# Windowed attention: buffer counts for weights and probabilities, and the query column order used by the bias load, mask, query write and output read

A Trainium2 kernel in Tile, reviewed for correctness before it was run.

## The reference

~~~python
import jax, jax.numpy as jnp
from jax import lax
import numpy as np
D_MODEL = 2048
BATCH = 1
SEQ = 256
DEPTH = 2
GRID_W = 64
N_HEADS = 64
HEAD_DIM = D_MODEL // N_HEADS
WIN_H = 8
WIN_W = 16
POOL_WINDOWS = (2, 4, 8, 16)
N_GROUPS = len(POOL_WINDOWS)
GROUP_CH = D_MODEL // N_GROUPS
D_FF = ((8 * D_MODEL + 3 * 256 - 1) // (3 * 256)) * 256
PLE_DIM = 256
N_MIXERS = 2
N_ATTN = (DEPTH + 1) // 2
N_POOL = DEPTH // 2
RMS_EPS = 1e-6
kernel_name = "hybrid_natten_poolformer_encoder"
def rms_norm(x, g):
    xf = x.astype(jnp.float32)
    y = xf * lax.rsqrt(jnp.mean(xf * xf, axis=-1, keepdims=True) + RMS_EPS)
    return (y * g.astype(jnp.float32)).astype(x.dtype)
def neighbourhood_attention(h, w_qkv, b_qkv, w_o, rpb):
    B, S, _ = h.shape
    rows = S // GRID_W
    kh = min(WIN_H, rows)
    qkv = (h @ w_qkv + b_qkv).reshape(B, S, 3, N_HEADS, HEAD_DIM)
    q = qkv[:, :, 0] * (HEAD_DIM ** -0.5)
    k = qkv[:, :, 1]
    v = qkv[:, :, 2]
    qc = jnp.arange(GRID_W)[:, None]
    kc = jnp.arange(GRID_W)[None, :]
    c_start = jnp.clip(qc - WIN_W // 2, 0, GRID_W - WIN_W)
    col_mask = (kc >= c_start) & (kc < c_start + WIN_W)
    dc_idx = jnp.clip(kc - qc, -(WIN_W - 1), WIN_W - 1) + (WIN_W - 1)
    mask = jnp.broadcast_to(col_mask[:, None, :], (GRID_W, kh, GRID_W)).reshape(GRID_W, kh * GRID_W)
    neg = jnp.finfo(jnp.float32).min
    def row_block(r):
        r_start = jnp.clip(r - kh // 2, 0, rows - kh)
        qb = lax.dynamic_slice_in_dim(q, r * GRID_W, GRID_W, axis=1)
        kb = lax.dynamic_slice_in_dim(k, r_start * GRID_W, kh * GRID_W, axis=1)
        vb = lax.dynamic_slice_in_dim(v, r_start * GRID_W, kh * GRID_W, axis=1)
        dr_idx = r_start + jnp.arange(kh) - r + (WIN_H - 1)
        bias = rpb[:, dr_idx[None, :, None], dc_idx[:, None, :]]
        bias = bias.reshape(N_HEADS, GRID_W, kh * GRID_W).astype(jnp.float32)
        s = jnp.einsum('bqhd,bkhd->bhqk', qb, kb).astype(jnp.float32) + bias[None]
        s = jnp.where(mask[None, None], s, neg)
        pr = jax.nn.softmax(s, axis=-1).astype(vb.dtype)
        return jnp.einsum('bhqk,bkhd->bqhd', pr, vb)
    o = lax.map(row_block, jnp.arange(rows))
    o = jnp.transpose(o, (1, 0, 2, 3, 4)).reshape(B, S, N_HEADS * HEAD_DIM)
    return o @ w_o
def multiscale_pool(h, w_pool, scale):
    B, S, D = h.shape
    hf = h.astype(jnp.float32)
    csum = jnp.concatenate([jnp.zeros((B, 1, D), jnp.float32), lax.cumsum(hf, axis=1)], axis=1)
    csum = csum.reshape(B, S + 1, N_GROUPS, GROUP_CH)
    t = jnp.arange(S)
    means = []
    for g, w in enumerate(POOL_WINDOWS):
        lo = jnp.clip(t - w // 2, 0, S)
        hi = jnp.clip(t + w - w // 2, 0, S)
        cnt = (hi - lo).astype(jnp.float32)
        cg = csum[:, :, g]
        seg = jnp.take(cg, hi, axis=1) - jnp.take(cg, lo, axis=1)
        means.append(seg / cnt[None, :, None])
    pooled = jnp.stack(means, axis=2)
    mixed = (pooled - hf.reshape(B, S, N_GROUPS, GROUP_CH)).astype(h.dtype)
    out = jnp.einsum('bsgc,gce->bsge', mixed, w_pool).reshape(B, S, D)
    return out * scale
def swiglu(h, w_gate, w_up, w_down):
    return (jax.nn.silu(h @ w_gate) * (h @ w_up)) @ w_down
def setup_inputs(seed: int = 0) -> dict:
    key = jax.random.key(seed)
    ks = jax.random.split(key, 24)
    f32 = jnp.float32
    nrm = lambda k, shape, s: jax.random.normal(k, shape, f32) * s
    gain = lambda k, shape: 1.0 + 0.01 * jax.random.normal(k, shape, f32)
    return {
        "x": nrm(ks[0], (BATCH, SEQ, D_MODEL), 1.0),
        "p": nrm(ks[1], (DEPTH, BATCH, SEQ, PLE_DIM), 1.0),
        "attn_norm_g": gain(ks[2], (N_ATTN, D_MODEL)),
        "w_qkv": nrm(ks[3], (N_ATTN, D_MODEL, 3 * D_MODEL), D_MODEL ** -0.5),
        "b_qkv": nrm(ks[4], (N_ATTN, 3 * D_MODEL), 0.01),
        "w_o": nrm(ks[5], (N_ATTN, D_MODEL, D_MODEL), D_MODEL ** -0.5),
        "rpb": nrm(ks[6], (N_ATTN, N_HEADS, 2 * WIN_H - 1, 2 * WIN_W - 1), 0.1),
        "pool_norm_g": gain(ks[7], (N_POOL, D_MODEL)),
        "w_pool": nrm(ks[8], (N_POOL, N_GROUPS, GROUP_CH, GROUP_CH), GROUP_CH ** -0.5),
        "pool_scale": 1.0 + 0.1 * jax.random.normal(ks[9], (N_POOL, D_MODEL), f32),
        "ffn_norm_g": gain(ks[10], (DEPTH, D_MODEL)),
        "w_gate": nrm(ks[11], (DEPTH, D_MODEL, D_FF), D_MODEL ** -0.5),
        "w_up": nrm(ks[12], (DEPTH, D_MODEL, D_FF), D_MODEL ** -0.5),
        "w_down": nrm(ks[13], (DEPTH, D_FF, D_MODEL), D_FF ** -0.5),
        "ple_norm_g": gain(ks[14], (DEPTH, D_MODEL)),
        "w_ple_gate": nrm(ks[15], (DEPTH, D_MODEL, D_MODEL), D_MODEL ** -0.5),
        "b_ple_gate": nrm(ks[16], (DEPTH, D_MODEL), 0.01),
        "w_ple_proj": nrm(ks[17], (DEPTH, PLE_DIM, D_MODEL), PLE_DIM ** -0.5),
        "final_norm_g": gain(ks[18], (D_MODEL,)),
    }
def reference(x, p, attn_norm_g, w_qkv, b_qkv, w_o, rpb, pool_norm_g, w_pool, pool_scale,
              ffn_norm_g, w_gate, w_up, w_down, ple_norm_g, w_ple_gate, b_ple_gate,
              w_ple_proj, final_norm_g):
    for i in range(DEPTH):
        j = i // N_MIXERS
        if i % N_MIXERS == 0:
            x = x + neighbourhood_attention(rms_norm(x, attn_norm_g[j]), w_qkv[j], b_qkv[j], w_o[j], rpb[j])
        else:
            x = x + multiscale_pool(rms_norm(x, pool_norm_g[j]), w_pool[j], pool_scale[j])
        x = x + swiglu(rms_norm(x, ffn_norm_g[i]), w_gate[i], w_up[i], w_down[i])
        gate = jax.nn.sigmoid(rms_norm(x, ple_norm_g[i]) @ w_ple_gate[i] + b_ple_gate[i])
        x = x + (p[i] @ w_ple_proj[i]) * gate
    return rms_norm(x, final_norm_g)
_first_inputs = setup_inputs
def setup_inputs(seed=0):
    import zlib
    import numpy as np
    out = dict(_first_inputs(seed))
    spreads = {}
    factors = {'attn_norm_g': 8.0,
     'b_qkv': 5.772,
     'rpb': 2.96,
     'pool_norm_g': 8.0,
     'ffn_norm_g': 6.747,
     'ple_norm_g': 8.0,
     'b_ple_gate': 8.0,
     'final_norm_g': 5.669}
    for name, (base, spread) in spreads.items():
        noise = np.random.default_rng([zlib.crc32(name.encode()), seed]).standard_normal(out[name].shape)
        drawn = base * np.exp(spread * noise) if base else spread * noise
        out[name] = __import__('jax').numpy.asarray(drawn.astype(out[name].dtype))
    for name, factor in factors.items():
        out[name] = (out[name] * factor).astype(out[name].dtype)
    return out
_narrow_inputs = setup_inputs
def setup_inputs(seed=0):
    out = dict(_narrow_inputs(seed))
    wider = {'pool_norm_g': 12.0,
     'ffn_norm_g': 3.3,
     'ple_norm_g': 12.0,
     'w_ple_gate': 3.33,
     'b_ple_gate': 12.0,
     'final_norm_g': 6.38}
    for name, times in wider.items():
        mean = out[name].mean()
        out[name] = (mean + times * (out[name] - mean)).astype(out[name].dtype)
    return out
_drawn_inputs = setup_inputs
def setup_inputs(seed=0):
    import zlib
    import numpy as np
    out = dict(_drawn_inputs(seed))
    spreads = {}
    factors = {'ple_norm_g': 64.0, 'w_ple_gate': 7.333, 'b_ple_gate': 64.0}
    for name, (base, spread) in spreads.items():
        noise = np.random.default_rng([zlib.crc32(name.encode()), seed]).standard_normal(out[name].shape)
        drawn = base * np.exp(spread * noise) if base else spread * noise
        out[name] = __import__('jax').numpy.asarray(drawn.astype(out[name].dtype))
    for name, factor in factors.items():
        out[name] = (out[name] * factor).astype(out[name].dtype)
    return out
~~~

## The kernel before

This version deadlocked:

~~~text
DeadlockException: Deadlock detected!
Tile p_0_3_0_972 (needed by I-973, InstTensorTensor from kernel.py::322) is waiting for a slot of tag 'prob' of pool 'attn3' (bufs=6); all of that tag's slots are held by p_0_0_0_714, p_0_0_1_752, p_0_1_0_800, p_0_1_1_838, p_0_2_0_886, p_0_2_1_924.
Tile ptp_0_0_0_1082 (needed by I-1083, InstMatmult from kernel.py::341) is waiting for a slot of tag 'tp' of pool 'pt' (bufs=2); all of that tag's slots are held by s_0_3_0_963, s_0_3_1_1001.
Tile rb_2_1961 (needed by I-1962, InstDMACopy from kernel.py::251) is waiting for a slot of tag 'rb' of pool 'attn' (bufs=1); all of that tag's slots are held by rb_1_1043.
Tile bm_1_0_0_1618 (needed by I-1619, InstTensorTensor from kernel.py::311) is waiting for a slot of tag 'bm' of pool 'attn2' (bufs=2); all of that tag's slots are held by bm_0_3_0_958, bm_0_3_1_996.
Tile vw_1_1943 (needed by I-1944, InstDMACopy from kernel.py::301) is waiting for a slot of tag 'vw' of pool 'attn' (bufs=1); all of that tag's slots are held by vw_0_1025.
Tile bb_0_0_9907 (needed by I-9908, InstDMACopy from kernel.py::208) is waiting for a slot of tag 'bcast' of pool 'work' (bufs=2); all of that tag's slots are held by vb_2_2510, vb_3_3428.
Tile sum_2_0_2_2294 (needed by I-2295, InstTensorTensor from kernel.py::275) is waiting for a slot of tag 'qk_sum' of pool 'attn2' (bufs=2); all of that tag's slots are held by sum_2_0_0_2276, sum_2_0_1_2285.
[cut]
~~~

~~~python
from contextlib import ExitStack
import concourse.bass as bass
import concourse.tile as tile
from concourse import mybir
from concourse._compat import with_exitstack
from concourse.masks import make_identity
F32 = mybir.dt.float32
F32R = mybir.dt.float32r
AF = mybir.ActivationFunctionType
ALU = mybir.AluOpType
AX = mybir.AxisListType
P = 128
D = 2048
NC = D // 512
KT = D // P
S = 256
D_FF = 5632
NF = D_FF // 512
HALVES = (6, 5)
HD = 32
GRID_W = 64
PLE = 256
EPS = 1e-6
WINDOWS = (2, 4, 8, 16)
KEY_LO = (0, 8, 24, 32)
RUN = 133
NEG = -1.0e30
LOOK = 2
class Weights:
    def __init__(self, tc, ctx, raw_bufs, half_bufs):
        self.nc = tc.nc
        self.raw = ctx.enter_context(tc.tile_pool(name="w_raw", bufs=raw_bufs))
        self.half = ctx.enter_context(tc.tile_pool(name="w_half", bufs=half_bufs))
        self.list, self.at, self.made = [], 0, []
    def add(self, key, src):
        self.list.append((key, src))
    def _make(self):
        key, src = self.list[len(self.made)]
        nk, n = src.shape[1], src.shape[2]
        raw = self.raw.tile([P, 2048], F32, tag="raw", name=f"raw_{len(self.made)}")
        self.nc.sync.dma_start(raw.rearrange("p (k n) -> p k n", n=n), src)
        parts = []
        for h in range(2):
            r = raw[:, h * 1024 : (h + 1) * 1024]
            wh = self.half.tile([P, 1024], F32R, tag="wh", name=f"wh_{len(self.made)}_{h}")
            wl = self.half.tile([P, 1024], F32R, tag="wl", name=f"wl_{len(self.made)}_{h}")
            self.nc.scalar.copy(wh, r)
            self.nc.vector.tensor_tensor(wl, r, wh.bitcast(F32), ALU.subtract)
            parts.append((wh.rearrange("p (k n) -> p k n", n=n), wl.rearrange("p (k n) -> p k n", n=n)))
        self.made.append((key, parts))
    def get(self, key):
        while len(self.made) < min(self.at + 1 + LOOK, len(self.list)):
            self._make()
        k, parts = self.made[self.at]
        assert k == key, (k, key)
        self.made[self.at] = None
        self.at += 1
        return parts
class Side:
    def __init__(self):
        self.q = []
    def add(self, f, after=0):
        self.q.append([after, f])
    def step(self):
        if self.q:
            if self.q[0][0] > 0:
                self.q[0][0] -= 1
            else:
                self.q.pop(0)[1]()
    def drain(self):
        while self.q:
            self.q.pop(0)[1]()
@with_exitstack
def tile_encoder(
    ctx: ExitStack,
    tc: tile.TileContext,
    x, p, attn_g, w_qkv, b_qkv, w_o, rpb, pool_g, w_pool, pool_scale,
    ffn_g, w_gate, w_up, w_down, ple_g, w_ple_gate, b_ple, w_ple_proj, final_g,
    band, inv_cnt, col_mask, out,
):
    nc = tc.nc
    W = Weights(tc, ctx, 4, 4)
    side = Side()
    const = ctx.enter_context(tc.tile_pool(name="const", bufs=1))
    at_pool = ctx.enter_context(tc.tile_pool(name="at_pool", bufs=4))
    small = ctx.enter_context(tc.tile_pool(name="small", bufs=2))
    work = ctx.enter_context(tc.tile_pool(name="work", bufs=2))
    ps = ctx.enter_context(tc.tile_pool(name="ps", bufs=6, space=bass.MemoryType.PSUM))
    pt = ctx.enter_context(tc.tile_pool(name="pt", bufs=2, space=bass.MemoryType.PSUM))
    def acc(name):
        return ps.tile([P, 512], F32, tag="acc", name=name)
    def tmp_ps(name):
        return pt.tile([P, 512], F32, tag="tp", name=name)
    def block(w, k0, nk, c0, n):
        return w[k0 : k0 + nk * P, c0 : c0 + n].rearrange("(k p) n -> p k n", p=P)
    wqkv = w_qkv[0]
    for g in range(4):
        for kind in range(3):
            for kc in range(4):
                W.add(("qkv", g, kind, kc), block(wqkv, kc * 512, 4, kind * D + g * 512, 512))
    for g in range(4):
        for c in range(NC):
            W.add(("wo", g, c), block(w_o[0], g * 512, 4, c * 512, 512))
    def ff_chunks(h):
        return range(0, HALVES[0]) if h == 0 else range(HALVES[0], NF)
    def ff_order(j):
        if j == 0:
            return [(m, kc) for m in (0, 1) for kc in range(3)] + [(0, 3), (1, 3)]
        return [(m, kc) for m in (0, 1) for kc in range(4)]
    def ple_order():
        first = [(c, kc) for c in (0, 1) for kc in range(3)] + [(0, 3), (1, 3)]
        return first + [(c, kc) for c in (2, 3) for kc in range(4)]
    for i in range(2):
        if i == 1:
            for hh in range(2):
                W.add(("proj", 1, hh), block(w_ple_proj[1], 0, 2, hh * 1024, 1024))
            for g in range(4):
                W.add(("pool", g), block(w_pool[0, g], 0, 4, 0, 512))
        for h in range(2):
            for j in ff_chunks(h):
                for m, kc in ff_order(j):
                    W.add(("ff", i, j, m, kc), block((w_gate, w_up)[m][i], kc * 512, 4, j * 512, 512))
            for c in range(NC):
                for j in ff_chunks(h):
                    W.add(("down", i, j, c), block(w_down[i], j * 512, 4, c * 512, 512))
        if i == 0:
            for hh in range(2):
                W.add(("proj", 0, hh), block(w_ple_proj[0], 0, 2, hh * 1024, 1024))
        for c, kc in ple_order():
            W.add(("ple", i, c, kc), block(w_ple_gate[i], kc * 512, 4, c * 512, 512))
    xt = x[0].rearrange("(t p) d -> p t d", p=P)
    xc = []
    for c in range(NC):
        xx = const.tile([P, 2, 512], F32, name=f"x_{c}")
        nc.sync.dma_start(xx, xt[:, :, c * 512 : (c + 1) * 512])
        xc.append(xx)
    rows = const.tile([P, P], F32, name="rows")
    for r0, n, src in (
        (0, 16, attn_g[0]), (16, 16, pool_g[0]), (32, 16, ffn_g[0]), (48, 16, ffn_g[1]),
        (64, 16, ple_g[0]), (80, 16, ple_g[1]), (96, 32, b_qkv[0, 0 : 2 * D]),
    ):
        nc.scalar.dma_start(rows[r0 : r0 + n, :], src.rearrange("(n k) -> n k", k=P))
    ident = const.tile([P, P], F32, name="ident")
    make_identity(nc, ident)
    half_neg = const.tile([P, 2], F32, name="half_neg")
    nc.gpsimd.memset(half_neg, -0.5)
    cols_ps = tmp_ps("cols_ps")
    nc.tensor.transpose(cols_ps[:, :P], rows, ident)
    cols = const.tile([P, P], F32, name="cols")
    nc.vector.tensor_copy(cols, cols_ps[:, :P])
    bq_s = const.tile([P, 16], F32, name="bq_s")
    nc.vector.tensor_scalar_mul(bq_s, cols[:, 96:112], float(HD) ** -0.5)
    def squares(ss, c):
        for t in range(2):
            junk = work.tile([P, 512], F32, tag="junk", name=f"junk_{c}_{t}")
            nc.scalar.activation(junk, xc[c][:, t, :], AF.Square, accum_out=ss[:, t, c : c + 1])
    def new_ss(name):
        return small.tile([P, 2, NC], F32, tag="ss", name=name)
    def finish_rstd(ss, name):
        ms = small.tile([P, 2], F32, tag="ms", name=f"ms_{name}")
        nc.vector.tensor_reduce(ms, ss, AX.X, ALU.add)
        m2 = small.tile([P, 2], F32, tag="m2", name=f"m2_{name}")
        nc.vector.tensor_scalar(m2, ms, 1.0 / D, EPS, ALU.mult, ALU.add)
        rs = small.tile([P, 2], F32, tag="rstd", name=f"rstd_{name}")
        nc.gpsimd.tensor_tensor(rs, m2, half_neg, ALU.pow)
        return rs
    def transposed(src, dst, kk, g0, name):
        tp = tmp_ps(f"tp_{name}_{kk}")
        for q in range(2):
            for t in range(2):
                nc.tensor.transpose(
                    tp[:, q * S + t * P : q * S + (t + 1) * P], src(t)[:, (kk + q) * P : (kk + q + 1) * P], ident
                )
        if g0 is None:
            v = tp.rearrange("p (q s) -> p q s", q=2)
            nc.scalar.copy(dst[:, kk : kk + 2, 0, :], v)
            nc.vector.tensor_tensor(dst[:, kk : kk + 2, 1, :], v, dst[:, kk : kk + 2, 0, :].bitcast(F32), ALU.subtract)
        else:
            for q in range(2):
                v = tp[:, q * S : (q + 1) * S]
                g = cols[:, g0 + kk + q : g0 + kk + q + 1]
                nc.scalar.activation(dst[:, kk + q, 0, :], v, AF.Copy, scale=g)
                nc.vector.scalar_tensor_tensor(
                    dst[:, kk + q, 1, :], v, g, dst[:, kk + q, 0, :].bitcast(F32), ALU.mult, ALU.subtract
                )
    def at_tile(name):
        return at_pool.tile([P, 4, 2, S], F32R, tag="at", name=name)
    def normed(c, gcol, name):
        a = at_tile(f"at_{name}_{c}")
        for kk in (0, 2):
            side.add(lambda kk=kk: transposed(lambda t: xc[c][:, t, :], a, kk, gcol + c * 4, f"{name}_{c}"))
        return a
    def product(accs, a, parts, k_first, k_last, nk=4, c0=0):
        per = nk // 2
        for k in range(nk):
            wh, wl = parts[k // per]
            rh, rl = wh[:, k % per, c0 : c0 + 512], wl[:, k % per, c0 : c0 + 512]
            for t in range(2):
                ah, al = a[:, k, 0, t * P : (t + 1) * P], a[:, k, 1, t * P : (t + 1) * P]
                first, last = k_first and k == 0, k_last and k == nk - 1
                nc.tensor.matmul(accs[t], lhsT=ah, rhs=rh, start=first, stop=False)
                nc.tensor.matmul(accs[t], lhsT=ah, rhs=rl, start=False, stop=False)
                nc.tensor.matmul(accs[t], lhsT=al, rhs=rh, start=False, stop=last)
            if k % per == per - 1:
                side.step()
    def bcast(row, name):
        b = work.tile([P, 512], F32, tag="bcast", name=name)
        nc.gpsimd.dma_start(b, row.partition_broadcast(P))
        return b
    def attention():
        es = ExitStack()
        ap_ = es.enter_context(tc.tile_pool(name="attn", bufs=1))
        ap2 = es.enter_context(tc.tile_pool(name="attn2", bufs=2))
        ap3 = es.enter_context(tc.tile_pool(name="attn3", bufs=6))
        ss = new_ss("ss_attn")
        at = []
        for c in range(NC):
            at.append(normed(c, 0, "attn"))
            side.drain()
        for c in range(NC):
            squares(ss, c)
        rstd = finish_rstd(ss, "attn")
        mask = ap_.tile([P, 2, 32], F32, name="mask")
        nc.scalar.dma_start(mask, col_mask)
        rb_ps = tmp_ps("rstd_bps")
        ones = ap_.tile([P, P], F32, name="ones")
        nc.gpsimd.memset(ones, 1.0)
        for t in range(2):
            dg = ap2.tile([P, P], F32, tag="diag", name=f"diag_{t}")
            nc.vector.tensor_scalar_mul(dg, ident, rstd[:, t : t + 1])
            nc.tensor.matmul(rb_ps[:, t * P : (t + 1) * P], lhsT=ones, rhs=dg, start=True, stop=True)
        rstd_b = ap_.tile([P, S], F32, name="rstd_b")
        nc.vector.tensor_copy(rstd_b, rb_ps[:, :S])
        qz = []
        for f in range(4):
            z = ap_.tile([P, 4, S], F32, name=f"qz_{f}")
            nc.gpsimd.memset(z, 0.0)
            qz.append(z)
        kT = [None] * 4
        rb_tiles, vw_tiles, oT = {}, {}, {}
        def load_bias(g):
            rb = ap_.tile([P, 16, RUN], F32, tag="rb", name=f"rb_{g}")
            for blk in range(2):
                for r in range(4):
                    start = (7 - r) * 31 + 15 - 8 - 8 * blk
                    src = bass.AP(
                        tensor=rpb.tensor, offset=rpb.offset + g * 16 * 465 + start,
                        ap=[[-1, 16], [465, 16], [1, RUN]],
                    )
                    p0 = blk * 64 + r * 16
                    nc.gpsimd.dma_start(rb[p0 : p0 + 16], src)
            rb_tiles[g] = rb
        def qk(g, kind):
            accs = [acc(f"qk_{g}_{kind}_{f}") for f in range(4)]
            for kc in range(4):
                parts = W.get(("qkv", g, kind, kc))
                for k in range(4):
                    wh, wl = parts[k // 2]
                    for f in range(4):
                        first, last = kc == 0 and k == 0, kc == 3 and k == 3
                        cols_ = slice(f * P, (f + 1) * P)
                        nc.tensor.matmul(
                            accs[f], lhsT=wh[:, k % 2, cols_], rhs=at[kc][:, k].rearrange("p a s -> p (a s)"),
                            start=first, stop=False,
                        )
                        nc.tensor.matmul(
                            accs[f][:, :S], lhsT=wl[:, k % 2, cols_], rhs=at[kc][:, k, 0, :], start=False, stop=last
                        )
                    if k % 2 == 1:
                        side.step()
            for f in range(4):
                lo = ap2.tile([P, S], F32, tag="qk_lo", name=f"lo_{g}_{kind}_{f}")
                nc.scalar.copy(lo, accs[f][:, S:])
                sm = ap2.tile([P, S], F32, tag="qk_sum", name=f"sum_{g}_{kind}_{f}")
                nc.vector.tensor_tensor(sm, accs[f][:, :S], lo, ALU.add)
                nc.vector.tensor_tensor(sm, sm, rstd_b, ALU.mult)
                b = g * 4 + f
                if kind == 0:
                    for j in range(4):
                        pr = slice(j * HD, (j + 1) * HD)
                        nc.scalar.activation(
                            qz[f][pr, j, :].rearrange("p (b r c) -> p r b c", b=4, r=4),
                            sm[pr, :].rearrange("p (r b c) -> p r b c", r=4, b=4), AF.Identity, bias=bq_s[pr, b : b + 1], scale=float(HD) ** -0.5
                        )
                else:
                    kt_ = ap_.tile([P, S], F32, tag=f"kT{f}", name=f"kT_{g}_{f}")
                    nc.scalar.activation(kt_, sm, AF.Identity, bias=cols[:, 112 + b : 113 + b])
                    kT[f] = kt_
        def v_proj(g):
            vb = bcast(b_qkv[0, 2 * D + g * 512 : 2 * D + (g + 1) * 512], f"vb_{g}")
            accs = [acc(f"v_{g}_{t}") for t in range(2)]
            for kc in range(4):
                product(accs, at[kc], W.get(("qkv", g, 2, kc)), kc == 0, kc == 3)
            v = ap_.tile([P, 2, 512], F32, tag="v", name=f"v_{g}")
            for t in range(2):
                nc.vector.scalar_tensor_tensor(v[:, t, :], accs[t], rstd[:, t : t + 1], vb, ALU.mult, ALU.add)
            vw = ap_.tile([P, 4, 512], F32, tag="vw", name=f"vw_{g}")
            for b in range(4):
                for r in range(4):
                    s0 = (r % 2) * 64 + KEY_LO[b]
                    nc.gpsimd.dma_start(vw[r * 32 : (r + 1) * 32, b, :], v[s0 : s0 + 32, r // 2, :])
            vw_tiles[g] = vw
        probs = {}
        def scores(g, f, pr):
            rb = rb_tiles[g]
            bm = ap2.tile([P, 4, 4, 32], F32, tag="bm", name=f"bm_{g}_{f}_{pr}")
            off = 8 if pr == 0 else 0
            base = rb[:, f * 4 : f * 4 + 4, off : off + 1]
            for j in range(4):
                w1 = bass.AP(tensor=base.tensor, offset=base.offset + j * RUN, ap=[list(base.ap[0]), [31, 4], [1, 32]])
                nc.gpsimd.tensor_tensor(bm[:, j], w1, mask[:, pr : pr + 1, :].broadcast_to([P, 4, 32]), ALU.add)
            sp = tmp_ps(f"s_{g}_{f}_{pr}")
            for j in range(4):
                for blk in range(2):
                    b = 2 * pr + blk
                    qv = qz[f][:, j, b * 64 : (b + 1) * 64]
                    kv = kT[f].rearrange("p (r c) -> p r c", r=4)[:, :, KEY_LO[b] : KEY_LO[b] + 32]
                    nc.tensor.matmul(
                        sp[blk * 64 : blk * 64 + 64, j * P : (j + 1) * P], lhsT=qv, rhs=kv, start=True, stop=True
                    )
            s = ap3.tile([P, 4, P], F32, tag="prob", name=f"p_{g}_{f}_{pr}")
            nc.vector.tensor_tensor(
                s, sp.rearrange("p (j k) -> p j k", j=4), bm.rearrange("p j a b -> p j (a b)"), ALU.add
            )
            mx = ap2.tile([P, 4], F32, tag="mx", name=f"mx_{g}_{f}_{pr}")
            nc.vector.tensor_reduce(mx, s, AX.X, ALU.max, negate=True)
            sm = ap2.tile([P, 4], F32, tag="sm", name=f"sm_{g}_{f}_{pr}")
            for j in range(4):
                nc.scalar.activation(
                    s[:, j, :], s[:, j, :], AF.Exp, bias=mx[:, j : j + 1], accum_out=sm[:, j : j + 1]
                )
            rc = ap2.tile([P, 4], F32, tag="rc", name=f"rc_{g}_{f}_{pr}")
            nc.vector.reciprocal(rc, sm)
            nc.gpsimd.tensor_tensor(s, s, rc.unsqueeze(2).broadcast_to([P, 4, P]), ALU.mult)
            probs[f, pr] = s
        ptT = {}
        def prob_t(g, f, pr):
            s = probs.pop((f, pr))
            tp = tmp_ps(f"ptp_{g}_{f}_{pr}")
            for j in range(4):
                nc.tensor.transpose(tp[:, j * P : (j + 1) * P], s[:, j, :], ident)
            o = ap2.tile([P, 4, P], F32, tag="ptT", bufs=3, name=f"pT_{g}_{f}_{pr}")
            nc.scalar.copy(o, tp.rearrange("p (j k) -> p j k", j=4))
            ptT[f, pr] = o
        def attend(g, f):
            op = tmp_ps(f"o_{g}_{f}")
            for pr in range(2):
                pT = ptT.pop((f, pr))
                for blk in range(2):
                    b = 2 * pr + blk
                    for j in range(4):
                        h = f * 4 + j
                        nc.tensor.matmul(
                            op[j * HD : (j + 1) * HD, b * 64 : (b + 1) * 64],
                            lhsT=vw_tiles[g][:, b, h * HD : (h + 1) * HD], rhs=pT[:, j, blk * 64 : blk * 64 + 64],
                            start=True, stop=True,
                        )
            o = oT[g]
            src = op[:, :S].rearrange("p (b r c) -> p r b c", b=4, r=4)
            hi = o[:, f, 0, :].rearrange("p (r b c) -> p r b c", r=4, b=4)
            lo = o[:, f, 1, :].rearrange("p (r b c) -> p r b c", r=4, b=4)
            nc.scalar.copy(hi, src)
            nc.vector.tensor_tensor(lo, src, hi.bitcast(F32), ALU.subtract)
        def queue_scores(g):
            for f in range(4):
                for pr in range(2):
                    side.add(lambda f=f, pr=pr: scores(g, f, pr))
        def queue_attend(g):
            oT[g] = ap2.tile([P, 4, 2, S], F32R, tag="oT", name=f"oT_{g}")
            for f in range(4):
                side.add(lambda f=f: (prob_t(g, f, 0), prob_t(g, f, 1)))
                side.add(lambda f=f: attend(g, f))
        def out_proj(g, last):
            for c in range(NC):
                accs = [acc(f"wo_{g}_{c}_{t}") for t in range(2)]
                product(accs, oT[g], W.get(("wo", g, c)), True, True)
                for t in range(2):
                    nc.vector.tensor_tensor(xc[c][:, t, :], xc[c][:, t, :], accs[t], ALU.add)
                if last is not None:
                    last(c)
        for g in range(4):
            load_bias(g)
            qk(g, 0)
            qk(g, 1)
            side.drain()
            queue_scores(g)
            v_proj(g)
            side.drain()
            queue_attend(g)
        return out_proj, es
    def ffn(i, at, rstd_of, after_chunk):
        es = ExitStack()
        ht_pool = es.enter_context(tc.tile_pool(name=f"ht_{i}", bufs=HALVES[0]))
        fw = es.enter_context(tc.tile_pool(name=f"fw_{i}", bufs=2))
        ht = {}
        def hidden(j, rstd):
            accs = [[acc(f"ff_{i}_{j}_{m}_{t}") for t in range(2)] for m in range(2)]
            seen = [0, 0]
            sg = []
            for m, kc in ff_order(j):
                product(accs[m], at[kc], W.get(("ff", i, j, m, kc)), seen[m] == 0, seen[m] == 3)
                seen[m] += 1
                if m == 0 and seen[0] == 4:
                    if rstd[0] is None:
                        rstd[0] = rstd_of()
                    for t in range(2):
                        s = fw.tile([P, 512], F32, tag=f"sg{t}", name=f"sg_{i}_{j}_{t}")
                        nc.scalar.activation(s, accs[0][t], AF.Silu, scale=rstd[0][:, t : t + 1])
                        sg.append(s)
            hs = []
            for t in range(2):
                h = fw.tile([P, 512], F32, tag=f"h{t}", name=f"h_{i}_{j}_{t}")
                nc.vector.scalar_tensor_tensor(h, accs[1][t], rstd[0][:, t : t + 1], sg[t], ALU.mult, ALU.mult)
                hs.append(h)
            ht[j] = ht_pool.tile([P, 4, 2, S], F32R, tag="ht", name=f"ht_{i}_{j}")
            for n, kk in enumerate((0, 2)):
                side.add(lambda kk=kk: transposed(lambda t: hs[t], ht[j], kk, None, f"h_{i}_{j}"), 1 - n)
        rstd = [None]
        for h in range(2):
            js = list(ff_chunks(h))
            for j in js:
                hidden(j, rstd)
            for c in range(NC):
                accs = [acc(f"dn_{i}_{h}_{c}_{t}") for t in range(2)]
                for j in js:
                    if j == js[-1]:
                        side.drain()
                    product(accs, ht[j], W.get(("down", i, j, c)), j == js[0], j == js[-1])
                for t in range(2):
                    nc.vector.tensor_tensor(xc[c][:, t, :], xc[c][:, t, :], accs[t], ALU.add)
                if h == 1:
                    after_chunk(c)
        es.close()
    def transposed_p(i, pool):
        pr = pool.tile([P, 2, PLE], F32, name=f"p_{i}")
        nc.gpsimd.dma_start(pr, p[i, 0].rearrange("(t p) k -> p t k", p=P))
        pT = pool.tile([P, 2, 2, S], F32R, name=f"pT_{i}")
        transposed(lambda t: pr[:, t, :], pT, 0, None, f"p_{i}")
        return pT
    def project_p(i, pT, pool):
        pp = pool.tile([P, 2, D], F32, name=f"pp_{i}")
        for hh in range(2):
            parts = W.get(("proj", i, hh))
            for c2 in range(2):
                c = hh * 2 + c2
                accs = [acc(f"pp_{i}_{c}_{t}") for t in range(2)]
                product(accs, pT, parts, True, True, nk=2, c0=c2 * 512)
                for t in range(2):
                    nc.scalar.copy(pp[:, t, c * 512 : (c + 1) * 512], accs[t])
        return pp
    def ple(i, at, rstd_of, pp, after_chunk):
        es = ExitStack()
        pw = es.enter_context(tc.tile_pool(name=f"pw_{i}", bufs=2))
        accs, seen, rstd = {}, {}, None
        for c, kc in ple_order():
            if c not in accs:
                accs[c] = [acc(f"pl_{i}_{c}_{t}") for t in range(2)]
                seen[c] = 0
            product(accs[c], at[kc], W.get(("ple", i, c, kc)), seen[c] == 0, seen[c] == 3)
            seen[c] += 1
            if seen[c] < 4:
                continue
            if rstd is None:
                rstd = rstd_of()
            bb = bcast(b_ple[i, c * 512 : (c + 1) * 512], f"bb_{i}_{c}")
            for t in range(2):
                z = pw.tile([P, 512], F32, tag=f"z{t}", name=f"z_{i}_{c}_{t}")
                nc.vector.scalar_tensor_tensor(z, accs[c][t], rstd[:, t : t + 1], bb, ALU.mult, ALU.add)
                nc.scalar.activation(z, z, AF.Sigmoid)
                nc.vector.tensor_tensor(z, z, pp[:, t, c * 512 : (c + 1) * 512], ALU.mult)
                nc.vector.tensor_tensor(xc[c][:, t, :], xc[c][:, t, :], z, ALU.add)
            after_chunk(c)
        es.close()
    def pool_mixer(rstd_of, after_chunk):
        es = ExitStack()
        mp = es.enter_context(tc.tile_pool(name="mix", bufs=1))
        m2 = es.enter_context(tc.tile_pool(name="mix2", bufs=2))
        bands, counts = [], []
        for g in range(4):
            raw = m2.tile([P, 2, S], F32, tag="braw", name=f"braw_{g}")
            nc.gpsimd.dma_start(raw, band[g])
            b = mp.tile([P, 2, S], F32R, name=f"band_{g}")
            nc.gpsimd.tensor_copy(b, raw)
            bands.append(b)
            ic = mp.tile([P, S], F32, name=f"icnt_{g}")
            nc.gpsimd.dma_start(ic, inv_cnt[g].partition_broadcast(P))
            counts.append(ic)
        rstd = rstd_of()
        def mixed(g):
            xh = m2.tile([P, 2, 512], F32R, tag="xh", name=f"xh_{g}")
            xl = m2.tile([P, 2, 512], F32R, tag="xl", name=f"xl_{g}")
            for t in range(2):
                nc.scalar.activation(xh[:, t, :], xc[g][:, t, :], AF.Copy, scale=rstd[:, t : t + 1])
                nc.vector.scalar_tensor_tensor(
                    xl[:, t, :], xc[g][:, t, :], rstd[:, t : t + 1], xh[:, t, :].bitcast(F32), ALU.mult, ALU.subtract
                )
            a = at_tile(f"mx_{g}")
            for kk in (0, 2):
                mps = tmp_ps(f"mix_{g}_{kk}")
                for q in range(2):
                    n = 0
                    for t in range(2):
                        for part in (xh, xl):
                            nc.tensor.matmul(
                                mps[:, q * S : (q + 1) * S], lhsT=part[:, t, (kk + q) * P : (kk + q + 1) * P],
                                rhs=bands[g][:, t, :], start=(n == 0), stop=(n == 3),
                            )
                            n += 1
                for q in range(2):
                    tm = m2.tile([P, S], F32, tag="tm", name=f"tm_{g}_{kk}_{q}")
                    nc.vector.tensor_tensor(tm, mps[:, q * S : (q + 1) * S], counts[g], ALU.mult)
                    gc = cols[:, 16 + g * 4 + kk + q : 17 + g * 4 + kk + q]
                    nc.scalar.activation(a[:, kk + q, 0, :], tm, AF.Copy, scale=gc)
                    nc.vector.scalar_tensor_tensor(
                        a[:, kk + q, 1, :], tm, gc, a[:, kk + q, 0, :].bitcast(F32), ALU.mult, ALU.subtract
                    )
            return a
        nxt = mixed(0)
        for g in range(4):
            cur = nxt
            sc = bcast(pool_scale[0, g * 512 : (g + 1) * 512], f"sc_{g}")
            if g < 3:
                nxt = mixed(g + 1)
            accs = [acc(f"pm_{g}_{t}") for t in range(2)]
            product(accs, cur, W.get(("pool", g)), True, True)
            for t in range(2):
                z = m2.tile([P, 512], F32, tag="pz", name=f"pz_{g}_{t}")
                nc.vector.tensor_tensor(z, accs[t], sc, ALU.mult)
                nc.vector.tensor_tensor(xc[g][:, t, :], xc[g][:, t, :], z, ALU.add)
            after_chunk(g)
        es.close()
    def into(at, ss, gcol, name):
        def f(c):
            side.drain()
            at.append(normed(c, gcol, name))
            squares(ss, c)
        return f
    out_proj, attn_scope = attention()
    f_at, f_ss = [], new_ss("ss_f0")
    for g in range(4):
        if g == 3:
            side.drain()
        out_proj(g, into(f_at, f_ss, 32, "f0") if g == 3 else None)
    attn_scope.close()
    g_at, g_ss = [], new_ss("ss_p0")
    ffn(0, f_at, lambda: finish_rstd(f_ss, "f0"), into(g_at, g_ss, 64, "p0"))
    with tc.tile_pool(name="ple0", bufs=1) as pool0:
        pp0 = project_p(0, transposed_p(0, pool0), pool0)
        m_ss = new_ss("ss_m")
        ple(0, g_at, lambda: finish_rstd(g_ss, "p0"), pp0, lambda c: squares(m_ss, c))
    pool1 = ctx.enter_context(tc.tile_pool(name="ple1", bufs=1))
    pp1 = project_p(1, transposed_p(1, pool1), pool1)
    f_at1, f_ss1 = [], new_ss("ss_f1")
    pool_mixer(lambda: finish_rstd(m_ss, "m"), into(f_at1, f_ss1, 48, "f1"))
    g_at1, g_ss1 = [], new_ss("ss_p1")
    ffn(1, f_at1, lambda: finish_rstd(f_ss1, "f1"), into(g_at1, g_ss1, 80, "p1"))
    o_ss = new_ss("ss_o")
    ple(1, g_at1, lambda: finish_rstd(g_ss1, "p1"), pp1, lambda c: squares(o_ss, c))
    rs = finish_rstd(o_ss, "o")
    ov = out[0].rearrange("(t p) d -> p t d", p=P)
    for c in range(NC):
        fg = bcast(final_g[c * 512 : (c + 1) * 512], f"fg_{c}")
        for t in range(2):
            nc.vector.scalar_tensor_tensor(xc[c][:, t, :], xc[c][:, t, :], rs[:, t : t + 1], fg, ALU.mult, ALU.mult)
        nc.sync.dma_start(ov[:, :, c * 512 : (c + 1) * 512], xc[c])
_INS = [
    "x", "p", "attn_norm_g", "w_qkv", "b_qkv", "w_o", "rpb", "pool_norm_g", "w_pool", "pool_scale",
    "ffn_norm_g", "w_gate", "w_up", "w_down", "ple_norm_g", "w_ple_gate", "b_ple_gate", "w_ple_proj", "final_norm_g",
]
_OUTS = [((1, 256, 2048), "float32")]
def _shape_constants():
    import numpy as np
    t = np.arange(S)
    band = np.zeros((4, S, S), np.float32)
    inv = np.zeros((4, S), np.float32)
    for g, w in enumerate(WINDOWS):
        lo, hi = np.clip(t - w // 2, 0, S), np.clip(t + w - w // 2, 0, S)
        cnt = (hi - lo).astype(np.float32)
        inv[g] = np.float32(1.0) / cnt
        band[g] = ((t[:, None] >= lo[None]) & (t[:, None] < hi[None])).astype(np.float32)
        band[g][t, t] -= cnt
    band = np.ascontiguousarray(band.reshape(4, 2, P, S).transpose(0, 2, 1, 3))
    mask = np.zeros((2, 4, 16, 2, 32), np.float32)
    for blk in range(2):
        for pr in range(2):
            b = 2 * pr + blk
            c = 16 * b + np.arange(16)
            c0 = np.clip(c - 8, 0, GRID_W - 16)
            kc = KEY_LO[b] + np.arange(32)
            ok = (kc[None] >= c0[:, None]) & (kc[None] < c0[:, None] + 16)
            mask[blk, :, :, pr, :] = np.where(ok, np.float32(0.0), np.float32(NEG))[None]
    return {"band": band, "inv_cnt": inv, "col_mask": mask.reshape(P, 2, 32)}
def kernel(**inputs):
    import numpy as _np
    import concourse.bacc as _bacc
    import concourse.tile as _tile
    from concourse import mybir as _mybir
    from concourse.bass_utils import run_bass_kernel_spmd as _run
    nc = _bacc.Bacc("TRN2", target_bir_lowering=False, num_devices=1)
    arrays, args = {}, []
    given = {name: _np.ascontiguousarray(inputs[name]) for name in _INS}
    given.update(_shape_constants())
    for name, a in given.items():
        arrays[f"in_{name}_dram"] = a
        args.append(nc.dram_tensor(f"in_{name}_dram", a.shape, _mybir.dt.from_np(a.dtype), kind="ExternalInput").ap())
    for i, (shape, dtype) in enumerate(_OUTS):
        dt = _mybir.dt.from_np(_np.dtype(dtype))
        args.append(nc.dram_tensor(f"out_{i}_dram", shape, dt, kind="ExternalOutput").ap())
    with _tile.TileContext(nc) as tc:
        tile_encoder(tc, *args)
    r = _run(nc, [arrays], core_ids=[0])
    got = tuple(r.results[0][f"out_{i}_dram"] for i in range(len(_OUTS)))
    return got[0]
~~~

## The change

The change gives the probability tiles enough slots to hold all eight blocks of a head group at once, and pays for the SBUF by keeping one raw weight buffer fewer. It also stores the 16 query columns of each block in reverse. The relative-position bias can then be loaded with a forward partition step of +1, and the reversal is done by on-chip reads when queries are written and when attention output is evacuated. The host-built column mask follows the same reversed order.

~~~diff
--- before.py
+++ after.py
@@ -25,8 +25,13 @@
 KEY_LO = (0, 8, 24, 32)
 RUN = 133
 NEG = -1.0e30
 LOOK = 2
+def reversed_last(v):
+    step, n = v.ap[-1]
+    return bass.AP(
+        tensor=v.tensor, offset=v.offset + step * (n - 1), ap=[list(d) for d in v.ap[:-1]] + [[-step, n]]
+    )
 class Weights:
     def __init__(self, tc, ctx, raw_bufs, half_bufs):
         self.nc = tc.nc
         self.raw = ctx.enter_context(tc.tile_pool(name="w_raw", bufs=raw_bufs))
@@ -78,9 +83,9 @@
     ffn_g, w_gate, w_up, w_down, ple_g, w_ple_gate, b_ple, w_ple_proj, final_g,
     band, inv_cnt, col_mask, out,
 ):
     nc = tc.nc
-    W = Weights(tc, ctx, 4, 4)
+    W = Weights(tc, ctx, 3, 4)
     side = Side()
     const = ctx.enter_context(tc.tile_pool(name="const", bufs=1))
     at_pool = ctx.enter_context(tc.tile_pool(name="at_pool", bufs=4))
     small = ctx.enter_context(tc.tile_pool(name="small", bufs=2))
@@ -210,9 +215,9 @@
     def attention():
         es = ExitStack()
         ap_ = es.enter_context(tc.tile_pool(name="attn", bufs=1))
         ap2 = es.enter_context(tc.tile_pool(name="attn2", bufs=2))
-        ap3 = es.enter_context(tc.tile_pool(name="attn3", bufs=6))
+        ap3 = es.enter_context(tc.tile_pool(name="attn3", bufs=8))
         ss = new_ss("ss_attn")
         at = []
         for c in range(NC):
             at.append(normed(c, 0, "attn"))
@@ -241,12 +246,12 @@
         def load_bias(g):
             rb = ap_.tile([P, 16, RUN], F32, tag="rb", name=f"rb_{g}")
             for blk in range(2):
                 for r in range(4):
-                    start = (7 - r) * 31 + 15 - 8 - 8 * blk
+                    start = (7 - r) * 31 - 8 - 8 * blk
                     src = bass.AP(
                         tensor=rpb.tensor, offset=rpb.offset + g * 16 * 465 + start,
-                        ap=[[-1, 16], [465, 16], [1, RUN]],
+                        ap=[[1, 16], [465, 16], [1, RUN]],
                     )
                     p0 = blk * 64 + r * 16
                     nc.gpsimd.dma_start(rb[p0 : p0 + 16], src)
             rb_tiles[g] = rb
@@ -279,9 +284,9 @@
                     for j in range(4):
                         pr = slice(j * HD, (j + 1) * HD)
                         nc.scalar.activation(
                             qz[f][pr, j, :].rearrange("p (b r c) -> p r b c", b=4, r=4),
-                            sm[pr, :].rearrange("p (r b c) -> p r b c", r=4, b=4), AF.Identity, bias=bq_s[pr, b : b + 1], scale=float(HD) ** -0.5
+                            reversed_last(sm[pr, :].rearrange("p (r b c) -> p r b c", r=4, b=4)), AF.Identity, bias=bq_s[pr, b : b + 1], scale=float(HD) ** -0.5
                         )
                 else:
                     kt_ = ap_.tile([P, S], F32, tag=f"kT{f}", name=f"kT_{g}_{f}")
                     nc.scalar.activation(kt_, sm, AF.Identity, bias=cols[:, 112 + b : 113 + b])
@@ -355,9 +360,9 @@
                             lhsT=vw_tiles[g][:, b, h * HD : (h + 1) * HD], rhs=pT[:, j, blk * 64 : blk * 64 + 64],
                             start=True, stop=True,
                         )
             o = oT[g]
-            src = op[:, :S].rearrange("p (b r c) -> p r b c", b=4, r=4)
+            src = reversed_last(op[:, :S].rearrange("p (b r c) -> p r b c", b=4, r=4))
             hi = o[:, f, 0, :].rearrange("p (r b c) -> p r b c", r=4, b=4)
             lo = o[:, f, 1, :].rearrange("p (r b c) -> p r b c", r=4, b=4)
             nc.scalar.copy(hi, src)
             nc.vector.tensor_tensor(lo, src, hi.bitcast(F32), ALU.subtract)
@@ -583,9 +588,9 @@
     mask = np.zeros((2, 4, 16, 2, 32), np.float32)
     for blk in range(2):
         for pr in range(2):
             b = 2 * pr + blk
-            c = 16 * b + np.arange(16)
+            c = 16 * b + 15 - np.arange(16)
             c0 = np.clip(c - 8, 0, GRID_W - 16)
             kc = KEY_LO[b] + np.arange(32)
             ok = (kc[None] >= c0[:, None]) & (kc[None] < c0[:, None] + 16)
             mask[blk, :, :, pr, :] = np.where(ok, np.float32(0.0), np.float32(NEG))[None]
~~~

## The check

The check is the build for the chip, then a run in the instruction-level simulator with its race detector on. The run must end, and the outputs must be finite and agree with the reference within bounds. The ways it can end:

A. it passes
B. a data race: two accesses to the same memory (SBUF, PSUM or DRAM) that nothing orders, a PSUM bank conflict among them
C. a semaphore race: a wait that different increments can meet, or an increment or clear that is not ordered with a wait and can change what the wait sees
D. deadlock or hang: instructions wait on each other for ever, whether the build finds the cycle, the simulator stops, or the run times out
E. NaN or inf turns up in an output or on the way
F. wrong values: finite, but they differ from the reference by more than the check allows
G. a read of memory that was never written or still holds another tile's data, or an access out of bounds
H. the build refuses the kernel: no space, an operand or instruction that the hardware rules do not allow, or a check of the builder such as low-precision accumulation
I. the chip stops the program with an error

## The review, before the run

**Slots of `prob`.** `queue_scores(g)` queues eight `scores` calls. They run in the eight `side.step()` calls of `v_proj(g)` or in the `side.drain()` after it, and `queue_attend(g)` comes later. Eight `p_g_f_pr` tiles are therefore live before the first `prob_t`. With six slots, `s_0_3_0` and `s_0_3_1` held both `tp` banks and blocked `ptp_0_0_0`. With `bufs=8` every `s` tile can be evacuated. `prob_t(g)` is drained before `queue_scores(g+1)`, so eight suffice for each group.

**Slots of `oT`.** This is the doubtful count. Four `oT` tiles share two slots, and `out_proj(0)` is traced after the whole group loop. `oT_2` waits for `oT_0`, and meanwhile `o_2_0` and `o_2_1` can hold both `tp` banks.
- `out_proj(0)` needs `wo` weights, so the group 3 QKV weights must be consumed first.
- `qk(3, ...)` needs `qz` and `kT` freed by `scores(2)`. Those `s_2` tiles precede `o_2_0` in the `tp` order.
- `v_3` needs `v_2` copied into `vw_2`, which needs only `attend(1)`.
- None of these needs `oT_2`, so `out_proj(0)` runs and frees the slot. `oT_3` follows `out_proj(1)` in the same way.

**Weights.** `LOOK = 2` makes three weights before the first is used: six `wh` tiles for four slots. The third only waits for the first product, which does not need it. Three `raw` slots are enough, since a raw tile dies after its splits.

**Other slots.** `rb`, `vw`, `v` and `kT` have one slot each, and each is last read before its successor is written. In the pool mixer the `at` tag peaks at four: `f1_0`, `f1_1`, `f1_2`, `mx_3`. `acc` peaks at four in `qk`, `hidden` and `ple`, under six.

**SBUF.** Per partition in attention: raw 24, halves 32, constants about 18, `at` 32, work 8, `attn` about 42, `attn2` about 31, `attn3` 16 KiB. The sum is about 203 KiB, roughly 4 KiB below the previous version. The Trainium skill's SBUF page gives about 208 KiB usable. PSUM is 6 + 2 banks.

**Bias index.** With `qc = 16b + 15 - c'` and `kc = KEY_LO[b] + m`, the needed index is `(7 - r + kr)*31 + KEY_LO[b] - 16b + m + c'`.
- The load gives `(7-r)*31 - 8 - 8*blk + c' + off + 31*kr + m`.
- `KEY_LO[b] - 16b` is 0, -8, -8, -16. The code gives 0, -8 with `off = 8` and -8, -16 with `off = 0`. These match.
- The largest run index is 8 + 93 + 31 = 132, below `RUN`. The smallest source index is 124 - 16 = 108. The largest within a head is 356, below 465.

**Mask and permutation.** `c = 16 * b + 15 - np.arange(16)` uses the same `c'`. The query write makes `out[b,r,c'] = in[r,b,15-c']`; `attend` reads `op[b,r,15-c]` into `c`. The two reversals cancel. Keys and `vw` are not reversed, and `kr*32+m` agrees on both sides.

**Reversed operand.** `reversed_last` moves the start by 15 and uses step -1 over 16, so it stays inside the block and partition. `sm` and `op` are both F32, so no bitcast is lost. The shape stays `[.., 4, 4, 16]`. The Trainium skill's VectorE page lists step ±1 among ordinary access patterns. Even a coarse range over the reversed read still overlaps all the matmuls that wrote `op`.

**Reads and ordering.** All 128 partitions of `rb`, all of `sp`, and `op[:, :S]` are written before they are read. `lo` depends on `hi`, so ScalarE and VectorE do not read the `op` bank together. The vector subtract has one PSUM input.

**Numerics.** The three-term split products are unchanged, and score matmuls stay F32. Masked scores reach -1e30 and give exp 0; every row keeps 64 valid keys.

The least trusted place is the negative-step view from `reversed_last`, as read by the builder and the simulator. Next is the reliance on reordering for `oT`.

A 0.71, B 0.03, C 0.01, D 0.08, E 0.01, F 0.06, G 0.03, H 0.06, I 0.01

Forecast: A

## The result

The version passed the check.

## Why

The earlier run decides the main point. In code order, `scores` for f = 3, pr = 0 first writes `s_0_3_0`, then `p_0_3_0`. The pr = 1 call then writes `s_0_3_1`, and only later does `prob_t` write `ptp_0_0_0`.

- `p_0_3_0` waited for a `prob` slot. All six were held by the tiles of f = 0, 1, 2, which come earlier in the code.
- The first of those, `p_0_0_0`, is freed by the transposes into `ptp_0_0_0`.
- `ptp_0_0_0` waited for one of two `tp` slots, both held by the earlier `s_0_3_0` and `s_0_3_1`.
- `s_0_3_0` is freed by the add that writes `p_0_3_0`, the first waiter.

`queue_scores` queues 4 × 2 = 8 calls, and `v_proj` makes 4 × 2 = 8 side steps, so eight probability tiles live before any `prob_t`. `bufs=8` gives each a slot, so every score bank can be emptied. No other edit adds slots, so this one removes the cycle. Seven slots were not run. By count, one `tp` bank would then be free for `ptp_0_0_0`, so eight need not be the smallest count that builds.

**Space.** Two more `prob` tiles cost 2 × 2 KiB, and one raw buffer fewer saves 8 KiB. By the review's total of about 203 KiB, four raw buffers with eight `prob` slots would take about 211 KiB, over the 208 KiB it quotes. That pairing was not run.

**`oT`.** In code order `oT_0` is written first, then `oT_1` and `oT_2`; `out_proj(0)` comes after the group loop. `oT_2` needs the slot of `oT_0`, which is freed by `out_proj(0)`. What `out_proj(0)` needs (the group 3 projections ahead of it in the weight list, `acc` banks, `oT_0`) does not need `oT_2` or a `tp` tile that comes after `o_2_0`. The build finding no deadlock agrees with this. The earlier dump says nothing on it.

**Column order.** Four lines must agree:
- Take `start` as the new code computes it. The old load gave column c the address `start + 15 - c`. The new load gives row c' the address `start + c'`. With c' = 15 - c these are equal.
- The mask uses `c = 16 * b + 15 - np.arange(16)`.
- The query write reads through `reversed_last`.
- The output read in `attend` reverses once more, and both `hi` and `lo` use that same `src`.

By the indexing, leaving out the mask, query or output change alone would give finite but wrong numbers. Without the output reversal, each block's 16 query columns would come out mirrored. Without the mask reversal, most columns would admit the wrong keys. Starting `reversed_last` at `n` instead of `n - 1` would read one element past each run of 16 columns. None of these was run.

**Order.** `lo` reads `hi`, so its vector read of the `op` bank follows the scalar read. The race detector found nothing.

**Not settled.** Whether the old load with partition step -1 would have worked is unknown, because that version stopped in the build. No run separates the slot edit from the column reversal, and no margin against the bounds is shown.

## On a chip

Nothing shown measures an F32 read with step -1 by ScalarE, from SBUF or from PSUM, or by VectorE from PSUM, so both users of `reversed_last` rest on the simulator alone.

## The review in hindsight

The forecast was right. The deciding steps were the count of eight live `prob` tiles against the two `tp` banks, and the index algebra ending in "The two reversals cancel."

The `oT` chain was the right place to spend effort. Like the weight look-ahead, it has a later tile waiting for a reader that is traced after it, and it was closed resource by resource. The line "`oT_3` follows `out_proj(1)` in the same way" was asserted rather than worked out. It holds, because what `out_proj(1)` needs (`out_proj(0)` before it, `oT_1`, `wo` weights and `acc` banks) does not include `oT_3`.

One support was weak. The cited "step ±1" is a condition for a fast mode on 16-bit data. It does not establish an F32 reversed read on ScalarE from SBUF or PSUM. The code argument shows that the view stays inside the block and partition; that the builder and the simulator accept the negative step was settled by the run.

## What to carry to other kernels

When a queue of producers is traced before its first consumer, count the tiles live at that point and compare with the slots, together with the banks that the producers hold while they wait. When a layout is reversed, list every reader and writer of that axis and check that each index still meets the same source element as before. When slots are added, count the bytes they cost and where the space comes from.
